# A change to a kernel

A Trainium2 kernel in raw Bass for eight cores. Each change is traced through the code before it is run; then its result is given, and at the end why.

## The inputs

From the reference program:

~~~python
D_MODEL = 1024
BATCH = 1
SEQ = 1024
DEPTH = 1
N_HEADS = 8
HEAD_DIM = 64
ATTN_WIDTH = N_HEADS * HEAD_DIM
IDX_HEADS = 8
IDX_DIM = 64
IDX_SCALE = (IDX_HEADS ** -0.5) * (IDX_DIM ** -0.5)
TOPK_MAX = 256
Q_BLOCK = 128
POOL_WINDOWS = (2, 4, 8, 16)
POOL_GROUPS = len(POOL_WINDOWS)
POOL_WIDTH = 512
POOL_GROUP_WIDTH = POOL_WIDTH // POOL_GROUPS
N_BRANCHES = 2
D_FF = -(-8 * D_MODEL // (3 * 256)) * 256
RMS_EPS = 1e-6
NEG_BIG = -1e30
IN_COLS = (ATTN_WIDTH, HEAD_DIM, HEAD_DIM, IDX_HEADS * IDX_DIM, IDX_DIM, IDX_HEADS,
           POOL_WIDTH, N_BRANCHES * D_MODEL)
D_IN = int(sum(IN_COLS))
IN_SPLITS = [int(c) for c in np.cumsum(IN_COLS)[:-1]]
kernel_name = "hybrid_dsa_pool_gated_block"
_drawn_inputs = setup_inputs
def setup_inputs(seed: int = 0) -> dict:
    key = jax.random.key(seed)
    ks = jax.random.split(key, 16)
    f32 = jnp.float32
    def w(k, shape, fan_in):
        return jax.random.normal(k, shape, f32) * (fan_in ** -0.5)
    def gain(k, shape):
        return 1.0 + 0.02 * jax.random.normal(k, shape, f32)
    L = DEPTH
    return {
        "x": jax.random.normal(ks[0], (BATCH, SEQ, D_MODEL), f32),
        "norm_mix": gain(ks[1], (L, D_MODEL)),
        "w_in": w(ks[2], (L, D_MODEL, D_IN), D_MODEL),
        "q_norm": gain(ks[3], (L, HEAD_DIM)),
        "k_norm": gain(ks[4], (L, HEAD_DIM)),
        "w_pool_group": w(ks[5], (L, POOL_GROUPS, POOL_GROUP_WIDTH, POOL_GROUP_WIDTH), POOL_GROUP_WIDTH),
        "pool_scale": gain(ks[6], (L, POOL_WIDTH)),
        "w_branch_attn": w(ks[7], (L, ATTN_WIDTH, D_MODEL), ATTN_WIDTH),
        "w_branch_pool": w(ks[8], (L, POOL_WIDTH, D_MODEL), POOL_WIDTH),
        "w_out": w(ks[9], (L, D_MODEL, D_MODEL), D_MODEL),
        "norm_ffn": gain(ks[10], (L, D_MODEL)),
        "w_ffn_gate": w(ks[11], (L, D_MODEL, D_FF), D_MODEL),
        "w_ffn_up": w(ks[12], (L, D_MODEL, D_FF), D_MODEL),
        "w_ffn_down": w(ks[13], (L, D_FF, D_MODEL), D_FF),
    }
def setup_inputs(seed=0):
    import zlib
    import numpy as np
    out = dict(_drawn_inputs(seed))
    spreads = {}
    factors = {'q_norm': 8.0, 'k_norm': 8.0, 'pool_scale': 5.833, 'norm_ffn': 4.348}
    for name, (base, spread) in spreads.items():
        noise = np.random.default_rng([zlib.crc32(name.encode()), seed]).standard_normal(out[name].shape)
        drawn = base * np.exp(spread * noise) if base else spread * noise
        out[name] = __import__('jax').numpy.asarray(drawn.astype(out[name].dtype))
    for name, factor in factors.items():
        out[name] = (out[name] * factor).astype(out[name].dtype)
    return out
~~~

## The kernel

This version passes the check below. Parts that the changes do not touch are left out, as marked.

~~~python
from contextlib import ExitStack
import numpy as np
import concourse.bass as bass
from concourse import mybir
F32 = mybir.dt.float32
F32R = mybir.dt.float32r
F16 = mybir.dt.float16
BF16 = mybir.dt.bfloat16
I32 = mybir.dt.int32
U8 = mybir.dt.uint8
ALU = mybir.AluOpType
ACT = mybir.ActivationFunctionType
AX = mybir.AxisListType
CORES = 8
P = 128
S = 1024
D = 1024
KD = D // P
HALF = 512
HD = 64
NH = 8
IH = 8
AW = NH * HD
KA = AW // P
POOL_WINDOWS = (2, 4, 8, 16)
G = len(POOL_WINDOWS)
NT = S // P
# ... lines 28 to 30 left out
KEEP = 256
RMS_EPS = 1e-6
IDX_SCALE = (IH ** -0.5) * (HD ** -0.5)
SLOPES = [2.0 ** (-8.0 * (h + 1) / NH) for h in range(NH)]
# ... lines 35 to 42 stand in the diff
HALO = max(POOL_WINDOWS)
EXT = P + K * HALO
EXT_PARTS = (P, K * HALO)
QI_BANKS = (7, 6, 2, 7)
HG = 2
# ... lines 48 to 53 stand in the diff
C_U = C_WI + IH
# ... lines 55 to 61 stand in the diff
    FFN += ([f"gu{_b + 1}.0", f"gu{_b + 1}.1"] if _b + 1 < NB else []) + [f"down{_b}"]
ITEMS = EARLY + FFN
AT = {name: n for n, name in enumerate(ITEMS)}
# ... lines 65 to 71 stand in the diff
def hybrid_block(nc):
    def given(name, shape):
        return nc.dram_tensor(name, shape, F32, kind="ExternalInput").ap()
    x_tiles = given("x_tiles", [NT, P, KD * P])
    x_ext = given("x_ext", [P, KD * EXT])
    x_rows = given("x_rows", [P, D])
    small_in = given("small", [P, N_SMALL])
    inv_count_in = given("inv_count", [1, G * P])
# ... lines 80 to 84 left out
    with ExitStack() as ctx:
        def sem(name):
            return ctx.enter_context(nc.semaphore(name))
        place = {"at": (nc.sbuf_base + 63) // 64 * 64}
        def sb(name, shape, dt=F32, size=4):
            a = nc.alloc_sbuf_tensor_at(name, shape, dt, offset=place["at"])
            place["at"] += (size * int(np.prod(shape[1:])) + 31) // 32 * 32
            return a
        ring_at = place["at"]
        ring = sb("ring", [P, RING, UNIT])
        after_ring = place["at"]
        place["at"] = ring_at
        ring_lo = sb("ring_lo", [P, RING, UNIT], F32R)
        assert place["at"] == after_ring
        ki_hi, ki_lo = sb("ki_hi", [P, S], F32R), sb("ki_lo", [P, S], F32R)
        qi_st = sb("qi_st", [P, IH, P], F32R)
        scores = sb("scores", [P, S])
        k_hi, k_lo = sb("k_hi", [P, S], F32R), sb("k_lo", [P, S], F32R)
# ... lines 103 to 106 left out
        high = sb("high", [P, HIGH, UNIT], F32R)
        assert place["at"] <= after_high
        place["at"] = after_high
        ident, ones = sb("ident", [P, P]), sb("ones", [P, P])
        small = sb("small_sb", [P, N_SMALL])
# ... lines 112 to 114 left out
        w_group = sb("w_group_sb", [P, G, P])
        kv_nat = sb("kv_nat", [P, NT, 2 * HD])
        ki_dup = sb("ki_dup", [P, NT, 2, HD])
        h_at = place["at"]
        h_t = sb("h_t", [P, KD, EXT])
        key_minus_row = sb("key_minus_row", [P, S])
        after_h = place["at"]
        bias = sb("bias", [P, S], F32R)
# ... lines 123 to 131 stand in the diff
        after_g = place["at"]
        place["at"] = g_at
        ext_sq = sb("ext_sq", [P, KD, EXT])
        assert place["at"] <= after_g
# ... lines 136 to 140 left out
        own_hi, own_lo = sb("own_hi", [P, KD, P], F32R), sb("own_lo", [P, KD, P], F32R)
        assert place["at"] == after_own
        place["at"] = g_at
        gate_hi1 = sb("gate_hi1", [P, UNIT], F32R)
        assert place["at"] == after_g
        place["at"] = after_own
        ms, rs = sb("ms", [P, NT + 1]), sb("rs", [P, NT + 1])
        ssq2 = sb("ssq2", [P, 1])
        ext_sqr, ext_diag = sb("ext_sqr", [P, EXT]), sb("ext_diag", [P, EXT])
# ... lines 150 to 160 stand in the diff
        row_sum, row_inv = sb("row_sum", [P, len(UNITS)]), sb("row_inv", [P, len(UNITS)])
        shared = place["at"]
        x_t = sb("x_t", [P, 4, KD, P])
        w_key = sb("w_key_sb", [P, KD, 3 * HD])
# ... lines 165 to 167 left out
        place["at"] = shared
        kn = sb("kn", [P, NT, 2, HD])
        relu = sb("relu", [P, 2, S])
        q_nat, q_s = sb("q_nat", [P, AW]), sb("q_s", [P, NH, 2, HD])
        q_f = sb("q_f", [P, K, NH, RUN])
        k_f = sb("k_f", [P, S])
        u_pad = sb("u_pad", [P, G, K, HALO + RUN])
        win = [sb(f"win{k}", [P, K, HALO + RUN]) for k in range(2)]
        pooled = sb("pooled", [P, G, P])
        place["at"] = max(place["at"], shared + 4 * (2 * S + 2 * NT * HG * P + KA * P + UNIT))
        pool_t_at = place["at"]
        pool_t = sb("pool_t", [P, G, P])
        indexer_end = place["at"]
        place["at"] = shared
        probs = sb("probs", [P, 2, S])
        probs_t = sb("probs_t", [P, 2, NT, HG, P])
        attn_t = sb("attn_t", [P, KA, P])
# ... lines 185 to 197 stand in the diff
        place["at"] = h_at
        wo_hi3 = sb("wo_hi3", [P, UNIT], F32R)
        assert place["at"] <= after_h
        wo_hi = [high[:, 0, :], wo_hi1[:], high[:, 1, :], wo_hi3[:]]
        place["at"] = shared
# ... lines 203 to 212 left out
        assert place["at"] <= after_h
        y = merged
        x2_sq = g_attn
# ... lines 216 to 223 stand in the diff
        def pair(b):
            return ps[:, b:b + 2, :].rearrange("p b n -> p (b n)")
        def turned(u):
            return pair(4) if UNITS[u][0] > 1 else ps[:, 4 + u % 2, :]
        def chunks(ap, n):
            return ap.rearrange("p (c n) -> p c n", c=n)
        w_landed = [sem(f"w_landed{k}") for k in range(RING)]
        x_landed = [sem(f"x_landed{k}") for k in range(4)]
        weights_used, key_done, sq_done, small_landed = sem("weights_used"), sem("key_done"), sem("sq_done"), sem("small_landed")
        key_landed = [sem(f"key_landed{k}") for k in range(2)]
        ext_landed, wi_landed, own_landed = sem("ext_landed"), sem("wi_landed"), sem("own_landed")
        count_landed, group_landed, y_done, y_stored = sem("count_landed"), sem("group_landed"), sem("y_done"), sem("y_stored")
# ... lines 236 to 243 stand in the diff
        pooled_done, bpool_done, gpool_done, mpool_done = sem("pooled_done"), sem("bpool_done"), sem("gpool_done"), sem("mpool_done")
        sq2_done, ms2_done, rs2_done, kit_done = sem("sq2_done"), sem("ms2_done"), sem("rs2_done"), sem("kit_done")
        kih_done, extsqr_done, sqr_done, qih_done = sem("kih_done"), sem("extsqr_done"), sem("sqr_done"), sem("qih_done")
        is_done, acc_done, relu_done, gq_done = sem("is_done"), sem("acc_done"), sem("relu_done"), sem("gq_done")
        kt_done, qt_done, u_first, group_done = sem("kt_done"), sem("qt_done"), sem("u_first"), sem("group_done")
        pt_done, bp_first, gattn_done, nm_done = sem("pt_done"), sem("bp_first"), sem("gattn_done"), sem("nm_done")
        tp_done, ex_done, pv_done, probst_done = sem("tp_done"), sem("ex_done"), sem("pv_done"), sem("probst_done")
        hi_done, mt_done = sem("hi_done"), sem("mt_done")
        mergedt_done, h2f_done, h2h_done, x2_done = sem("mergedt_done"), sem("h2f_done"), sem("h2h_done"), sem("x2_done")
        act_done, silu_done, actturn_done, acth_done = sem("act_done"), sem("silu_done"), sem("actturn_done"), sem("acth_done")
        ssq_done, wkg_done, extsum_done, ht_done = sem("ssq_done"), sem("wkg_done"), sem("extsum_done"), sem("ht_done")
        wi_done, qil_done, widx_done, kil_done = sem("wi_done"), sem("qil_done"), sem("widx_done"), sem("kil_done")
# ... lines 256 to 266 stand in the diff
        engines = ctx.enter_context(nc.Block())
        def landed(eng, n):
            eng.wait_ge(w_landed[n % RING], 16 * (n // RING + 1))
        def used(eng, name):
            eng.wait_ge(weights_used, AT[name] + 1)
        def wide(name):
            return chunks(ring[:, AT[name] % RING, :], 4)
# ... lines 274 to 312 left out
        def _(pool):
# ... lines 314 to 331 left out
            for j, n in enumerate(EXT_PARTS):
                pool.wait_ge(msext_done, j + 1)
                pool.tensor_tensor(rs_ext[0:n, j:j + 1], ms_ext[0:n, j:j + 1], minus_half[0:n, 0:1],
                                   ALU.pow).then_inc(rsext_done, 1)
            pool.wait_ge(extsq_done, 1)
            pool.wait_ge(small_landed, 16)
            pool.tensor_tensor(h_t[:], h_t[:], small[:, S_GAIN:S_GAIN + KD].unsqueeze(2).broadcast_to([P, KD, EXT]),
# ... lines 339 to 347 stand in the diff
            pool.wait_ge(kms_done, 1)
            pool.tensor_tensor(krs[:], kss[:], minus_half[:, 0:NT], ALU.pow).then_inc(krs_done, 1)
            pool.wait_ge(krs_done, 1)
            for o in range(2):
# ... lines 352 to 373 stand in the diff
            pool.wait_ge(qrs_done, 1)
# ... lines 375 to 380 stand in the diff
                pool.wait_ge(upad_done, 2 * (g + 1))
                src, d, k = u_pad[:, g], 1, 0
                while d < w:
                    pool.tensor_tensor(win[k][:, :, 2 * d - 1:], src[:, :, 2 * d - 1:], src[:, :, d - 1:HALO + RUN - d],
                                       ALU.add).then_inc(win_done, 1)
                    sums += 1
                    pool.wait_ge(win_done, sums)
                    src, d, k = win[k], 2 * d, 1 - k
                pool.tensor_tensor(src[:, :, HALO:], src[:, :, HALO:], chunks(inv_count[:, g, :], K),
                                   ALU.mult).then_inc(win_done, 1)
                sums += 1
                pool.wait_ge(win_done, sums)
                pool.tensor_tensor(chunks(pooled[:, g, :], K), src[:, :, HALO:], u_pad[:, g, :, HALO:],
                                   ALU.subtract).then_inc(pooled_done, 1)
                pool.wait_ge(pooled_done, g + 1)
            for half in range(2):
                cols = slice(half * HALF, (half + 1) * HALF)
# ... lines 398 to 420 stand in the diff
            rstd(1, ssq2[:], ms[:, NT:NT + 1], rs[:, NT:NT + 1], sq2_done, ms2_done, rs2_done, D, minus_half[:, 0:1])
            f = len(FFN) - 1
            slot, part = (N_EARLY + f) % RING, slice(0, UNIT // 2)
            pool.wait_ge(hi_done, f + 1)
            pool.tensor_tensor(ring_lo[:, slot, part], ring[:, slot, part], high[:, (f + 2) % HIGH, part].bitcast(F32),
                               ALU.subtract).then_inc(lastlo_done, 1)
        @engines.scalar
        def _(act):
            def key_out(t):
                act.wait_ge(key_done, t + 1)
                act.wait_ge(rs_done, t + 1)
                src, norm = ps[:, 4 + t % 3, :], rs[:, t:t + 1]
# ... lines 433 to 462 left out
            act.activation(own_hi[:], h_t[:, :, 0:P], ACT.Copy).then_inc(ownhi_done, 1)
            index_keys(1)
            index_queries(1)
            for h in range(IH):
                if h in (2, 4):
                    index_queries(h // 2 + 1)
                act.wait_ge(is_done, h + 1)
# ... lines 470 to 562 stand in the diff
            act.activation(sign_out[:], scores[:], ACT.Sign, scale=-1.0, bias=kept_from[:],
# ... lines 564 to 577 stand in the diff
            def softmax_exp(u):
                W = 2 * P * (UNITS[u][0] + 1)
# ... lines 580 to 582 left out
                act.activation(probs[:, u % 2, 0:W], pair(2 * (u % 2))[:, 0:W], ACT.Exp, bias=neg_max[:, u:u + 1],
                               accum_out=row_sum[:, u:u + 1]).then_inc(ex_done, 1)
# ... lines 585 to 641 left out
        def _(pe):
            def turn(dst, src, n):
                for c in range(n):
                    last = nc.tensor.transpose(dst[:, c * P:(c + 1) * P], src[:, c * P:(c + 1) * P], ident[:])
                return last
            def own(c):
                return h_t[:, c, 0:P]
            def streamed(name, dst, stationary, n=KD):
                for c in range(n):
                    if c % 4 == 0:
                        landed(pe, AT[f"{name}.{c // 4}"])
                    last = nc.tensor.matmul(dst, stationary(c), wide(f"{name}.{c // 4}")[:, c % 4, :],
                                            start=c == 0, stop=c == n - 1)
                    if c % 4 == 3:
                        last.then_inc(weights_used, 1)
# ... lines 657 to 669 stand in the diff
            def narrow(name, dst, cols, moving, last_use):
                for c in range(KD):
                    landed(pe, AT[f"{name}.{c // 4}"])
                    last = nc.tensor.matmul(dst, wide(f"{name}.{c // 4}")[:, c % 4, cols], moving(c),
                                            start=c == 0, stop=c == KD - 1)
                    if last_use and c % 4 == 3:
                        last.then_inc(weights_used, 1)
                return last
# ... lines 678 to 731 left out
            def index_queries(b):
# ... lines 733 to 737 left out
                last = narrow("qi", ps[:, QI_BANKS[b], 0:P], slice(b * P, (b + 1) * P), own, b == IH // 2 - 1)
                if b < IH // 2 - 1:
                    last.then_inc(qi_made, 1)
# ... lines 741 to 744 left out
            for c in range(KD):
                last = nc.tensor.matmul(ps[:, 1, 0:IH], own(c), w_wi[:, c, :], start=c == 0, stop=c == KD - 1)
# ... lines 747 to 757 stand in the diff
                if h >= 2:
                    pe.wait_ge(relu_done, h - 1)
                for half in range(2):
                    if h == 0:
                        pe.wait_ge(kih_done, half + 1)
                        pe.wait_ge(kil_done, half + 1)
                    cols = slice(half * HALF, (half + 1) * HALF)
                    dst = ps[:, 4 * (h % 2) + half, :]
                    nc.tensor.matmul(dst, qi_st[:, h, :], ki_hi[:, cols], start=True, stop=False)
# ... lines 767 to 783 stand in the diff
                    last.then_inc(u_first, 1)
# ... lines 785 to 803 stand in the diff
            def unit(a, u):
                k, g = UNITS[u]
                return a[:, k, g * HPG:(g + 1) * HPG, :].rearrange("p h r -> p (h r)")
            def products(u):
                if u >= 2:
                    pe.wait_ge(ex_done, u - 1)
                for span in spans(u):
                    nc.tensor.matmul(pair(2 * (u % 2))[:, span], unit(q_st, u), k_hi[:, span], start=True, stop=False)
                    nc.tensor.matmul(pair(2 * (u % 2))[:, span], unit(q_st, u), k_lo[:, span], start=False, stop=False)
            def distances(u):
                for span in spans(u):
                    last = nc.tensor.matmul(pair(2 * (u % 2))[:, span], unit(spread, u), bias[:, span], start=False, stop=True)
# ... lines 816 to 823 left out
            def values(i, half):
# ... lines 825 to 830 left out
                for c in range(half * n // 2, (half + 1) * n // 2):
                    last = nc.tensor.matmul(ps[0:HD, VALUE_BANKS[i], 0:HG * P], kv_nat[:, c, HD:2 * HD],
                                            probs_t[:, i % 2, c, :, :].rearrange("p g n -> p (g n)"), start=c == 0, stop=c == n - 1)
                if half:
                    last.then_inc(pv_done, 1)
            def attn_chunk(c):
# ... lines 837 to 843 stand in the diff
            pe.wait_ge(upad_done, 2 * G)
            pe.wait_ge(threshold_done, TOP_BIT + 2)
            branch("bp", 6, 0, lambda c: pool_t[:, c, :]).then_inc(bp_first, 1)
            keep_busy(7, 6)
            pe.wait_ge(spread_done, NH)
            pe.wait_ge(bias_done, 1)
# ... lines 850 to 952 left out
        def _(dve):
# ... lines 954 to 1024 left out
            for h in range(IH):
                if h in (2, 4):
                    index_queries(h // 2 + 1)
                dve.wait_ge(relu_done, h + 1)
                if h:
# ... lines 1030 to 1071 stand in the diff
            nc.vector.tensor_tensor(kept_from[:], threshold[:].bitcast(F32), kept_from[:], ALU.add).then_inc(kept_done, 1)
            dve.wait_ge(kept_done, 2)
            nc.vector.tensor_scalar(equal[:], scores[:], kept_from[:], None, ALU.is_equal).then_inc(select_step, 1)
            dve.wait_ge(select_step, 1)
            nc.vector.tensor_tensor_scan(rank[:], equal[:], equal[:], 0.0, ALU.add, ALU.max).then_inc(select_step, 1)
            dve.wait_ge(select_step, 2)
# ... lines 1078 to 1187 left out
    gate, up, down = np.asarray(w_ffn_gate)[0], np.asarray(w_ffn_up)[0], np.asarray(w_ffn_down)[0]
    cols = {"qi": w[:, C_QI:C_QI + IH * HD], "q": w[:, C_Q:C_Q + AW], "u": w[:, C_U:C_U + G * P],
            "bp": np.asarray(w_branch_pool)[0], "ba": np.asarray(w_branch_attn)[0]}
# ... lines 1191 to 1201 left out
    shared = {
        "x_tiles": np.stack([chunked(rows[t * P:(t + 1) * P].T).reshape(P, KD * P) for t in range(NT)]),
        "w_key": chunked(np.concatenate([w[:, C_K:C_K + 2 * HD], w[:, C_KI:C_KI + HD]], axis=1)),
        "w_wi": chunked(w[:, C_WI:C_WI + IH]),
        "w_group": np.ascontiguousarray(np.asarray(w_pool_group)[0].transpose(1, 0, 2)),
        "w_ring": np.stack([units[name] for name in ITEMS]),
    }
    padded = np.concatenate([np.zeros((HALO, D), rows.dtype), rows])
    twice = [np.concatenate([np.asarray(a)[0]] * 2).reshape(P, 1) for a in (q_norm, k_norm)]
    in_maps, owns = [], []
    for core in range(CORES):
        starts = [k * (S // K) + core * RUN for k in range(K)]
        own = np.concatenate([np.arange(at, at + RUN) for at in starts])
        halos = np.concatenate([padded[at:at + HALO] for at in starts])
        owns.append(own)
        counts = [1.0 / np.minimum(own + 1, width) for width in POOL_WINDOWS]
# ... lines 1218 to 1229 left out
    for core in range(CORES):
        y[owns[core]] = res.results[core]["out"]
    return y.reshape(1, S, D)
~~~

## The check

Each version is built for the chip and then run in the instruction-level simulator with its race detector on. The run must end, and the outputs must be finite and agree with the reference within bounds. A version can fail by a data race, a semaphore race, a deadlock, NaN or inf, wrong values, a read of memory that it has not written, or a refusal by the build. The simulator fills memory that was never written with NaN and refuses most reads of bytes that still belong to an earlier tile.

## Change 1, to the kernel above

~~~diff
--- before.py
+++ after.py
@@ -35,8 +35,9 @@
 MASKED = -3.0e38
 PENALTY = -1e30
 TOP_BIT = 30
-LOW_BITS = 16
-COUNT_SPLIT = S - 2 * KEEP
+SPLIT_COLS = S - 2 * KEEP
+MARK = 8
+QUARTER = HALF // 2
 ONE_STEP = 1.25 * 2.0 ** -24
 K = 4
 RUN = P // K
@@ -48,6 +49,7 @@
 HPG = NH // HG
 UNITS = [(k, g) for k in range(K - 1, -1, -1) for g in range(HG)]
 VALUE_BANKS = (6, 7, 6, 7)
+KEY_BANKS = (3, 6)
 C_Q, C_K, C_V, C_QI = 0, AW, AW + HD, AW + 2 * HD
 C_KI = C_QI + IH * HD
 C_WI = C_KI + HD
@@ -55,7 +57,7 @@
 C_GA = C_U + G * P
 C_GP = C_GA + D
 UNIT = 2048
-EARLY = [f"{name}.{k}" for name in ("qi", "q", "u", "gp0", "gp1", "ga0", "ga1", "bp", "ba") for k in range(2)]
+EARLY = [f"{name}.{k}" for name in ("qi", "q", "u", "gp1", "gp0", "ga0", "ga1", "bp", "ba") for k in range(2)]
 EARLY += [f"wo{j}.{k}" for k in range(2) for j in range(2)]
 FFN = ["gu0.0", "gu0.1"]
 for _b in range(NB):
@@ -65,7 +67,7 @@
 N_EARLY = len(EARLY)
 RING = 11
 WO = ["wo0.0", "wo1.0", "wo0.1", "wo1.1"]
-SPLIT = ["gp0.0", "gp0.1", "ga1.0", "ga1.1"]
+SPLIT = ["gp0.0", "gp0.1"]
 HIGH = 4
 S_GAIN, S_GAIN2, S_GQ, S_GK, S_PSC, S_POS = 0, KD, 2 * KD, 2 * KD + 1, 2 * KD + 2, 2 * KD + 2 + G
 N_SMALL = S_POS + 1
@@ -123,9 +125,6 @@
         match_at = place["at"]
         equal, rank = sb("equal", [P, S], F16, 2), sb("rank", [P, S], F16, 2)
         after_match = place["at"]
-        place["at"] = match_at
-        upper, upper_reached = sb("upper", [P, S], BF16, 2), sb("upper_reached", [P, S], BF16, 2)
-        assert place["at"] == after_match
         reached = sb("reached", [P, S], U8, 1)
         g_at = place["at"]
         g_pool, g_attn = sb("g_pool", [P, D]), sb("g_attn", [P, D])
@@ -150,11 +149,12 @@
         ms_ext, rs_ext = sb("ms_ext", [P, 2]), sb("rs_ext", [P, 2])
         minus_half = sb("minus_half", [P, NH])
         w_idx = sb("w_idx", [P, IH])
-        bit_value, bit_number = sb("bit_value", [P, TOP_BIT + 1], I32), sb("bit_number", [P, TOP_BIT + 1], I32)
+        flip_word = sb("flip_word", [P, 1], I32)
+        flip_mark = flip_word[:].bitcast(U8)[:, 1:2]
         counts, above = sb("counts", [P, 1]), sb("above", [P, 1])
         signs, still_needed, step = sb("signs", [P, 1]), sb("still_needed", [P, 1]), sb("step", [P, 1])
         kept_from = sb("kept_from", [P, 1])
-        flips, threshold, further = (sb(name, [P, 1], I32) for name in ("flips", "threshold", "further"))
+        negative, threshold = (sb(name, [P, 1], I32) for name in ("negative", "threshold"))
         kss, krs = sb("kss", [P, NT]), sb("krs", [P, NT])
         qss, qrs = sb("qss", [P, NH]), sb("qrs", [P, NH])
         row_max, neg_max = sb("row_max", [P, len(UNITS)]), sb("neg_max", [P, len(UNITS)])
@@ -185,13 +185,8 @@
         sign_out = probs[:, 1, :]
         attn_end = place["at"]
         assert key_end >= shared + 4 * (3 * S)
-        place["at"] = shared + 4 * 2 * S
-        relu_hi = sb("relu_hi", [P, UNIT // 2], F32R)
-        first_hi, last_hi = (ap.rearrange("p (c n) -> p c n", c=4) for ap in (high[:, 0, :], gate_hi1[:]))
-        half_hi = [ap.rearrange("p (c n) -> p c n", c=2)
-                   for ap in (qi_st[:].rearrange("p h n -> p (h n)"), relu_hi[:])]
-        gate_hi = [[first_hi[:, c, :] for c in range(4)], [last_hi[:, c, :] for c in range(4)],
-                   [half_hi[c // 2][:, c % 2, :] for c in range(4)], [first_hi[:, c, :] for c in range(4)]]
+        gate_hi = [high[:, 0, :], gate_hi1[:]]
+        q_sq = pooled
         place["at"] = attn_end
         wo_hi1 = sb("wo_hi1", [P, UNIT], F32R)
         wo_end = place["at"]
@@ -216,8 +211,6 @@
         place["at"] = match_at
         junk_k = sb("junk_k", [P, NT, HD])
         assert place["at"] <= after_match
-        junk_q = probs[:, 1, 0:AW].rearrange("p (h n) -> p h n", h=NH)
-        assert AW <= COUNT_SPLIT
         assert max(key_end, indexer_end, wo_end) <= nc.sbuf_usable_end, (
             key_end, indexer_end, wo_end, nc.sbuf_usable_end)
         ps = ctx.enter_context(nc.psum_tensor("ps", [P, 8, HALF], F32))
@@ -236,8 +229,9 @@
         set_up, ones_ready, iota_done, ident_ready = sem("set_up"), sem("ones_ready"), sem("iota_done"), sem("ident_ready")
         ms_done, rs_done, extsq_done, gained = sem("ms_done"), sem("rs_done"), sem("extsq_done"), sem("gained")
         extdiag_done, extrow_done = sem("extdiag_done"), sem("extrow_done")
-        msext_done, rsext_done, bits_ready, kv_done = sem("msext_done"), sem("rsext_done"), sem("bits_ready"), sem("kv_done")
+        msext_done, rsext_done, mark_ready, kv_done = sem("msext_done"), sem("rsext_done"), sem("mark_ready"), sem("kv_done")
         kms_done, krs_done, kn_done, qnat_done = sem("kms_done"), sem("krs_done"), sem("kn_done"), sem("qnat_done")
+        qsum_done = sem("qsum_done")
         qsq_done, qms_done, qrs_done, qs_done = sem("qsq_done"), sem("qms_done"), sem("qrs_done"), sem("qs_done")
         kf_done, kh_done, kl_done, qh_done = sem("kf_done"), sem("kh_done"), sem("kl_done"), sem("qh_done")
         qf_done, ql_done, upad_done, win_done = sem("qf_done"), sem("ql_done"), sem("upad_done"), sem("win_done")
@@ -256,11 +250,12 @@
         spread_done, bias_done, qk_done, attn_done = sem("spread_done"), sem("bias_done"), sem("qk_done"), sem("attn_done")
         ba_first, merged_done, t2_done, lo_done = sem("ba_first"), sem("merged_done"), sem("t2_done"), sem("lo_done")
         h2l_done, actl_done, y_first, masks_done = sem("h2l_done"), sem("actl_done"), sem("y_first"), sem("masks_done")
-        counted, choice_ready, threshold_done, select_step = sem("counted"), sem("choice_ready"), sem("threshold_done"), sem("select_step")
+        counted, flips_done, threshold_done, select_step = sem("counted"), sem("flips_done"), sem("threshold_done"), sem("select_step")
+        signs_counted = sem("signs_counted")
         signs_done, needed_done, step_done = sem("signs_done"), sem("needed_done"), sem("step_done")
         kept_done, qi_made = sem("kept_done"), sem("qi_made")
         normed_done, woh_done, wol_done, mergedl_done = sem("normed_done"), sem("woh_done"), sem("wol_done"), sem("mergedl_done")
-        ownhi_done, ownlo_done, upper_done = sem("ownhi_done"), sem("ownlo_done"), sem("upper_done")
+        ownhi_done, ownlo_done = sem("ownhi_done"), sem("ownlo_done")
         gateh_done, gatel_done = sem("gateh_done"), sem("gatel_done")
         lastlo_done = sem("lastlo_done")
         lg_done, ri_done, gated_done = sem("lg_done"), sem("ri_done"), sem("gated_done")
@@ -339,9 +334,7 @@
                                ALU.mult).then_inc(gained, 1)
             for t in range(2, NT):
                 tile_norm(t)
-            for b in range(TOP_BIT + 1):
-                pool.memset(bit_value[:, b:b + 1], 1 << b).then_inc(bits_ready, 1)
-                pool.memset(bit_number[:, b:b + 1], b).then_inc(bits_ready, 1)
+            pool.memset(flip_word[:], 1 << (MARK - 1)).then_inc(mark_ready, 1)
             pool.wait_ge(kv_done, 3 * NT)
             pool.wait_ge(key_done, NT)
             pool.tensor_scalar(kss[:], kss[:], 1.0 / HD, RMS_EPS, ALU.mult, ALU.add).then_inc(kms_done, 1)
@@ -352,22 +345,27 @@
                 pool.tensor_tensor(kn[:, :, o, :], kv_nat[:, :, 0:HD], krs[:].unsqueeze(2).broadcast_to([P, NT, HD]),
                                    ALU.mult).then_inc(kn_done, 1)
             pool.wait_ge(ownhi_done, 1)
+            pool.wait_ge(acc_done, IH)
             pool.tensor_tensor(own_lo[:], h_t[:, :, 0:P], own_hi[:].bitcast(F32), ALU.subtract).then_inc(ownlo_done, 1)
-            def gate_remainder(n):
+            def gate_parts(n):
                 slot = AT[SPLIT[n]] % RING
-                pool.wait_ge(gateh_done, 4 * (n + 1))
-                if n == 2:
-                    for k in range(2):
-                        part = slice(k * UNIT // 2, (k + 1) * UNIT // 2)
-                        hi = (qi_st[:].rearrange("p h n -> p (h n)"), relu_hi[:])[k]
-                        pool.tensor_tensor(ring_lo[:, slot, part], ring[:, slot, part], hi.bitcast(F32), ALU.subtract).then_inc(gatel_done, 1)
-                else:
-                    hi = gate_hi1[:] if n == 1 else high[:, 0, :]
-                    pool.tensor_tensor(ring_lo[:, slot, :], ring[:, slot, :], hi.bitcast(F32), ALU.subtract).then_inc(gatel_done, 2)
-            gate_remainder(0)
-            gate_remainder(1)
-            pool.wait_ge(qnat_done, 1)
-            pool.wait_ge(qsq_done, NH)
+                landed(pool, AT[SPLIT[n]])
+                pool.tensor_copy(gate_hi[n], ring[:, slot, :]).then_inc(gateh_done, 1)
+                pool.wait_ge(gateh_done, n + 1)
+                pool.tensor_tensor(ring_lo[:, slot, :], ring[:, slot, :], gate_hi[n].bitcast(F32), ALU.subtract).then_inc(gatel_done, 1)
+            pool.wait_ge(is_done, IH)
+            gate_parts(0)
+            pool.wait_ge(qnat_done, 2)
+            pool.tensor_tensor(q_sq[:].rearrange("p g n -> p (g n)"), q_nat[:], q_nat[:], ALU.mult).then_inc(qsq_done, 1)
+            pool.wait_ge(qsq_done, 1)
+            heads = chunks(q_sq[:].rearrange("p g n -> p (g n)"), NH)
+            width = HD // 2
+            while width > 1:
+                pool.tensor_tensor(heads[:, :, 0:width], heads[:, :, 0:width], heads[:, :, width:2 * width], ALU.add).then_inc(qsum_done, 1)
+                pool.wait_ge(qsum_done, HD.bit_length() - width.bit_length())
+                width //= 2
+            pool.tensor_tensor(qss[:], heads[:, :, 0], heads[:, :, 1], ALU.add).then_inc(qsum_done, 1)
+            pool.wait_ge(qsum_done, HD.bit_length() - 1)
             pool.tensor_scalar(qss[:], qss[:], 1.0 / HD, RMS_EPS, ALU.mult, ALU.add).then_inc(qms_done, 1)
             pool.wait_ge(qms_done, 1)
             pool.tensor_tensor(qrs[:], qss[:], minus_half[:, 0:NH], ALU.pow).then_inc(qrs_done, 1)
@@ -375,6 +373,7 @@
             for o in range(2):
                 pool.tensor_tensor(q_s[:, :, o, :], chunks(q_nat[:], NH), qrs[:].unsqueeze(2).broadcast_to([P, NH, HD]),
                                    ALU.mult).then_inc(qs_done, 1)
+            gate_parts(1)
             pool.wait_ge(count_landed, 16)
             sums = 0
             for g, w in enumerate(POOL_WINDOWS):
@@ -398,23 +397,20 @@
                 pool.wait_ge(kf_done, half + 1)
                 pool.wait_ge(kh_done, half + 1)
                 pool.tensor_tensor(k_lo[:, cols], k_f[:, cols], k_hi[:, cols].bitcast(F32), ALU.subtract).then_inc(kl_done, 1)
-            gate_remainder(2)
             pool.wait_ge(qh_done, 2)
             pool.wait_ge(qf_done, 2)
-            pool.wait_ge(gatel_done, 6)
             pool.tensor_tensor(q_st[HD:P], q_f[HD:P], q_st[HD:P].bitcast(F32), ALU.subtract).then_inc(ql_done, 1)
-            pool.wait_ge(ql_done, 1)
-            gate_remainder(3)
             def output_remainder(n):
                 slot = AT[WO[n]] % RING
                 pool.wait_ge(woh_done, n + 1)
                 pool.tensor_tensor(ring_lo[:, slot, :], ring[:, slot, :], wo_hi[n].bitcast(F32), ALU.subtract).then_inc(wol_done, 1)
+            pool.wait_ge(bias_done, 1)
             output_remainder(0)
             output_remainder(1)
+            pool.wait_ge(gpool_done, 4)
             for j in range(2):
                 cols = slice(j * HALF, (j + 1) * HALF)
                 pool.wait_ge(bpool_done, j + 1)
-                pool.wait_ge(gpool_done, j + 1)
                 pool.tensor_tensor(m_pool[:, cols], m_pool[:, cols], g_pool[:, cols], ALU.mult).then_inc(mpool_done, 1)
             output_remainder(2)
             output_remainder(3)
@@ -470,93 +466,63 @@
                 if h >= 2:
                     act.wait_ge(acc_done, h - 1)
                 act.activation(relu[:, h % 2, :], pair(4 * (h % 2)), ACT.Relu).then_inc(relu_done, 1)
-            def round_gate(n, c, count=1):
-                landed(act, AT[SPLIT[n]])
-                for k in range(c, c + count):
-                    act.activation(gate_hi[n][k], wide(SPLIT[n])[:, k, :], ACT.Copy).then_inc(gateh_done, 1)
-            act.wait_ge(is_done, IH)
-            round_gate(0, 0, 4)
-            act.wait_ge(acc_done, IH)
-            act.activation(upper[:], scores[:].bitcast(BF16).rearrange("p (n w) -> p n w", w=2)[:, :, 1],
-                           ACT.Copy).then_inc(upper_done, 1)
-            act.wait_ge(extsqr_done, 1)
-            round_gate(1, 0, 4)
-            def count(n, steps=1):
-                for m in range(n, n + steps):
-                    act.wait_ge(threshold_done, m)
-                    act.activation(sign_out[:, COUNT_SPLIT:], scores[:, COUNT_SPLIT:], ACT.Sign, scale=-1.0,
-                                   bias=threshold[:].bitcast(F32), accum_out=signs[:]).then_inc(counted, 1)
-            def square_head(h):
-                act.activation(junk_q[:, h, :], ps[:, 6, h * HD:(h + 1) * HD], ACT.Square,
-                               accum_out=qss[:, h:h + 1]).then_inc(qsq_done, 1)
-            def pad(g):
-                act.wait_ge(u_first, 1) if g < 2 else used(act, "u.1")
-                src = ps[:, 7 - g // 2, (g % 2) * EXT:(g % 2 + 1) * EXT]
-                act.activation(u_pad[:, g, :, HALO:], chunks(src[:, 0:P], K), ACT.Copy).then_inc(upad_done, 1)
-                act.activation(u_pad[:, g, :, 0:HALO], chunks(src[:, P:EXT], K), ACT.Copy).then_inc(upad_done, 1)
             def keys_high(half):
                 act.wait_ge(kt_done, half + 1)
-                act.activation(k_hi[:, half * HALF:(half + 1) * HALF], ps[:, 2 + half, :], ACT.Copy,
+                act.activation(k_hi[:, half * HALF:(half + 1) * HALF], ps[:, KEY_BANKS[half], :], ACT.Copy,
                                scale=small[:, S_GK:S_GK + 1]).then_inc(kh_done, 1)
             def keys_full(half):
-                act.activation(k_f[:, half * HALF:(half + 1) * HALF], ps[:, 2 + half, :], ACT.Copy,
+                act.activation(k_f[:, half * HALF:(half + 1) * HALF], ps[:, KEY_BANKS[half], :], ACT.Copy,
                                scale=small[:, S_GK:S_GK + 1]).then_inc(kf_done, 1)
+            for half in range(2):
+                keys_high(half)
+                keys_full(half)
+            def count(n):
+                act.wait_ge(threshold_done, n)
+                act.activation(sign_out[:, SPLIT_COLS:], scores[:, SPLIT_COLS:], ACT.Sign, scale=-1.0,
+                               bias=threshold[:].bitcast(F32), accum_out=signs[:]).then_inc(signs_counted, 1)
+            def query_half(half):
+                if half == 0:
+                    used(act, "q.1")
+                cols = slice(half * QUARTER, (half + 1) * QUARTER)
+                act.activation(q_nat[:, cols], ps[:, 2, cols], ACT.Copy).then_inc(qnat_done, 1)
+            def padded(g):
+                return ps[:, 7 - g // 2, (g % 2) * EXT:(g % 2 + 1) * EXT]
+            def pad_rows(g):
+                act.wait_ge(u_first, 1) if g < 2 else used(act, "u.1")
+                act.activation(u_pad[:, g, :, HALO:], chunks(padded(g)[:, 0:P], K), ACT.Copy).then_inc(upad_done, 1)
+            def pad_halo(g):
+                act.activation(u_pad[:, g, :, 0:HALO], chunks(padded(g)[:, P:EXT], K), ACT.Copy).then_inc(upad_done, 1)
             def queries(half):
                 heads = slice(half * HPG, (half + 1) * HPG)
                 return heads, pair(4).rearrange("p (h k r) -> p k h r", h=NH, k=K)[:, :, heads, :]
             def queries_high(half):
                 act.wait_ge(qt_done, 1)
+                act.wait_ge(gq_done, 1)
                 heads, src = queries(half)
                 act.activation(q_st[:, :, heads, :], src, ACT.Copy, scale=gq[:]).then_inc(qh_done, 1)
             def queries_full(half):
                 heads, src = queries(half)
                 act.activation(q_f[HD:P, :, heads, :], src[HD:P], ACT.Copy, scale=gq[HD:P, :]).then_inc(qf_done, 1)
-            def gate(j, name, bank, into, done):
+            def gate(j, name, bank, into, done, cols=slice(0, HALF)):
                 used(act, f"{name}{j}.1")
-                act.activation(into[:, j * HALF:(j + 1) * HALF], ps[:, bank + j, :], ACT.Sigmoid).then_inc(done, 1)
-            used(act, "q.1")
-            act.activation(q_nat[:], ps[:, 6, :], ACT.Copy).then_inc(qnat_done, 1)
-            act.wait_ge(gq_done, 1)
-            for h in range(NH):
-                square_head(h)
-            for half in range(2):
-                keys_high(half)
-                keys_full(half)
-            pad(0)
-            pad(1)
-            round_gate(2, 0, 4)
-            pad(2)
-            pad(3)
-            queries_high(0)
-            queries_high(1)
-            count(16)
-            queries_full(0)
-            count(17)
-            queries_full(1)
-            count(18)
-            used(act, "gp0.0")
-            round_gate(3, 0)
-            count(19)
-            round_gate(3, 1)
-            count(20)
-            gate(0, "gp", 0, g_pool, gpool_done)
-            count(21)
-            round_gate(3, 2)
-            count(22)
-            round_gate(3, 3)
-            count(23, 2)
-            gate(1, "gp", 0, g_pool, gpool_done)
-            count(25)
-            for g in range(G):
-                if g == 0:
-                    act.wait_ge(group_done, 1)
-                act.activation(pool_t[:, g, :], ps[:, 2, g * P:(g + 1) * P], ACT.Copy,
-                               scale=small[:, S_PSC + g:S_PSC + g + 1]).then_inc(pt_done, 1)
-                if g % 2:
-                    count(26 + g // 2)
-            count(28, 2)
-            gate(0, "ga", 4, g_attn, gattn_done)
-            count(30, 2)
+                act.activation(into[:, j * HALF + cols.start:j * HALF + cols.stop], ps[:, bank + j, cols],
+                               ACT.Sigmoid).then_inc(done, 1)
+            quarters = [slice(0, QUARTER), slice(QUARTER, HALF)]
+            beside = {5: lambda: query_half(0), 6: lambda: query_half(1),
+                      17: lambda: queries_high(0), 18: lambda: queries_high(1),
+                      19: lambda: queries_full(0), 20: lambda: queries_full(1),
+                      23: lambda: gate(1, "gp", 0, g_pool, gpool_done, quarters[0]),
+                      24: lambda: gate(1, "gp", 0, g_pool, gpool_done, quarters[1]),
+                      28: lambda: gate(0, "gp", 0, g_pool, gpool_done, quarters[0]),
+                      29: lambda: gate(0, "gp", 0, g_pool, gpool_done, quarters[1])}
+            for n in range(1, TOP_BIT + 2):
+                count(n)
+                if n in beside:
+                    beside[n]()
+                if n in (9, 11, 14, 15):
+                    pad_rows((9, 11, 14, 15).index(n))
+                if n in (10, 12, 15, 16):
+                    pad_halo((10, 12, 15, 16).index(n))
             act.wait_ge(threshold_done, TOP_BIT + 2)
             act.activation(step[:], threshold[:].bitcast(F32), ACT.Abs, scale=ONE_STEP).then_inc(step_done, 1)
             act.wait_ge(kept_done, 2)
@@ -564,14 +530,19 @@
                            accum_out=signs[:]).then_inc(signs_done, 1)
             act.wait_ge(signs_done, 1)
             act.activation(still_needed[:], signs[:], ACT.Copy, scale=0.5, bias=KEEP - S / 2).then_inc(needed_done, 1)
-            gate(1, "ga", 4, g_attn, gattn_done)
+            act.wait_ge(group_done, 1)
+            for g in range(G):
+                act.activation(pool_t[:, g, :], ps[:, 2, g * P:(g + 1) * P], ACT.Copy,
+                               scale=small[:, S_PSC + g:S_PSC + g + 1]).then_inc(pt_done, 1)
             def round_output(n):
                 landed(act, AT[WO[n]])
                 act.activation(wo_hi[n], ring[:, AT[WO[n]] % RING, :], ACT.Copy).then_inc(woh_done, 1)
+            used(act, "gp0.1")
             act.wait_ge(ql_done, 1)
-            act.wait_ge(group_done, 1)
             round_output(0)
+            gate(0, "ga", 4, g_attn, gattn_done)
             round_output(1)
+            gate(1, "ga", 4, g_attn, gattn_done)
             def branch_pool(j):
                 act.wait_ge(bp_first, 1) if j == 0 else used(act, "bp.1")
                 act.activation(m_pool[:, j * HALF:(j + 1) * HALF], ps[:, 6 + j, :], ACT.Copy).then_inc(bpool_done, 1)
@@ -657,13 +628,13 @@
             def streamed_parts(name, dst):
                 for k in range(2):
                     n = SPLIT.index(f"{name}.{k}")
-                    hi, lo = gate_hi[n], chunks(ring_lo[:, AT[SPLIT[n]] % RING, :], 4)
-                    pe.wait_ge(gateh_done, 4 * (n + 1))
+                    hi, lo = (chunks(part, 4) for part in (gate_hi[n], ring_lo[:, AT[SPLIT[n]] % RING, :]))
+                    pe.wait_ge(gateh_done, n + 1)
                     pe.wait_ge(ownlo_done, 1)
                     for c in range(4):
-                        nc.tensor.matmul(dst, own_hi[:, 4 * k + c, :], hi[c], start=k == 0 and c == 0, stop=False)
-                        nc.tensor.matmul(dst, own_lo[:, 4 * k + c, :], hi[c], start=False, stop=False)
-                    pe.wait_ge(gatel_done, 2 * (n + 1))
+                        nc.tensor.matmul(dst, own_hi[:, 4 * k + c, :], hi[:, c, :], start=k == 0 and c == 0, stop=False)
+                        nc.tensor.matmul(dst, own_lo[:, 4 * k + c, :], hi[:, c, :], start=False, stop=False)
+                    pe.wait_ge(gatel_done, n + 1)
                     for c in range(4):
                         last = nc.tensor.matmul(dst, own_hi[:, 4 * k + c, :], lo[:, c, :], start=False, stop=k == 1 and c == 3)
                     last.then_inc(weights_used, 1)
@@ -747,11 +718,20 @@
             last.then_inc(wi_done, 1)
             turn_index_key(NT - 1)
             index_queries(1)
+            def turn_keys():
+                pe.wait_ge(kn_done, 2)
+                for half in range(2):
+                    for c in range(4):
+                        last = nc.tensor.transpose(ps[:, KEY_BANKS[half], c * P:(c + 1) * P],
+                                                   kn[:, 4 * half + c, :, :].rearrange("p a d -> p (a d)"), ident[:])
+                    last.then_inc(kt_done, 1)
             pe.wait_ge(widx_done, 1)
             pe.wait_ge(kv_done, 3 * NT)
             for h in range(IH):
                 if h in (2, 4):
                     index_queries(h // 2 + 1)
+                if h == 6:
+                    turn_keys()
                 if h % 2 == 0:
                     pe.wait_ge(qih_done, h + 2)
                     pe.wait_ge(qil_done, h + 2)
@@ -767,17 +747,11 @@
                     last = nc.tensor.matmul(dst, qi_st[:, h, :], ki_lo[:, cols], start=False, stop=True)
                 last.then_inc(is_done, 1)
             pe.wait_ge(qil_done, IH)
-            streamed("q", ps[:, 6, :], own)
-            pe.wait_ge(kn_done, 2)
-            for half in range(2):
-                for c in range(4):
-                    last = nc.tensor.transpose(ps[:, 2 + half, c * P:(c + 1) * P],
-                                               kn[:, 4 * half + c, :, :].rearrange("p a d -> p (a d)"), ident[:])
-                last.then_inc(kt_done, 1)
+            streamed("q", ps[:, 2, :], own)
             for g in range(G):
                 if g == 2:
-                    pe.wait_ge(qnat_done, 1)
-                    pe.wait_ge(qsq_done, NH)
+                    pe.wait_ge(kh_done, 2)
+                    pe.wait_ge(kf_done, 2)
                 last = narrow("u", ps[:, 7 - g // 2, (g % 2) * EXT:(g % 2 + 1) * EXT], slice(g * P, (g + 1) * P),
                               lambda c: h_t[:, c, :], g == G - 1)
                 if g == 1:
@@ -785,19 +759,17 @@
             pe.wait_ge(qs_done, 2)
             pe.wait_ge(relu_done, IH)
             turn(pair(4), q_s[:].rearrange("p h o d -> p (h o d)"), NH).then_inc(qt_done, 1)
+            streamed("gp1", ps[:, 1, :], own)
             streamed_parts("gp0", ps[:, 0, :])
-            streamed("gp1", ps[:, 1, :], own)
-            pe.wait_ge(kh_done, 2)
-            pe.wait_ge(kf_done, 2)
+            pe.wait_ge(qh_done, 2)
+            pe.wait_ge(qf_done, 2)
+            streamed("ga0", ps[:, 4, :], own)
             pe.wait_ge(group_landed, 16)
             for g in range(G):
                 pe.wait_ge(pooled_done, g + 1)
                 last = nc.tensor.matmul(ps[:, 2, g * P:(g + 1) * P], w_group[:, g, :], pooled[:, g, :], start=True, stop=True)
             last.then_inc(group_done, 1)
-            pe.wait_ge(qh_done, 2)
-            pe.wait_ge(qf_done, 2)
-            streamed("ga0", ps[:, 4, :], own)
-            streamed_parts("ga1", ps[:, 5, :])
+            streamed("ga1", ps[:, 5, :], own)
             def spans(u):
                 W = 2 * P * (UNITS[u][0] + 1)
                 return [slice(at, min(at + HALF, W)) for at in range(0, W, HALF)]
@@ -837,7 +809,7 @@
                 return attn_t[:, c, :]
             pe.wait_ge(kl_done, 2)
             pe.wait_ge(ql_done, 1)
-            pe.wait_ge(gpool_done, 2)
+            pe.wait_ge(gpool_done, 4)
             pe.wait_ge(pt_done, G)
             products(0)
             products(1)
@@ -1030,42 +1002,27 @@
                     dve.wait_ge(acc_done, h)
                 nc.vector.scalar_tensor_tensor(scores[:], relu[:, h % 2, :], w_idx[:, h:h + 1], scores[:],
                                                ALU.mult, ALU.add).then_inc(acc_done, 1)
-            def count_reached(value, compare, into, n):
-                if n:
-                    dve.wait_ge(counted, n)
-                nc.vector.tensor_scalar(reached[:], scores[:], value, 0.0, compare, ALU.add,
+            def count_reached(value, compare, into, n, cols=slice(0, S)):
+                nc.vector.tensor_scalar(reached[:, cols], scores[:, cols], value, 0.0, compare, ALU.add,
                                         accum_out=into[:]).then_inc(counted, 1)
-                dve.wait_ge(counted, n + 1)
+                dve.wait_ge(counted, n)
             dve.wait_ge(acc_done, IH)
-            dve.wait_ge(bits_ready, 2 * (TOP_BIT + 1))
-            count_reached(0.0, ALU.is_ge, counts, 0)
-            nc.vector.tensor_scalar(flips[:], counts[:], float(KEEP), -1.0, ALU.is_lt, ALU.mult).then_inc(choice_ready, 1)
-            dve.wait_ge(choice_ready, 1)
-            nc.vector.tensor_tensor(threshold[:], flips[:], bit_value[:, TOP_BIT:], ALU.bitwise_xor).then_inc(threshold_done, 1)
-            dve.wait_ge(upper_done, 1)
-            for n, b in enumerate(range(TOP_BIT, LOW_BITS - 1, -1), 1):
+            count_reached(0.0, ALU.is_ge, counts, 1)
+            nc.vector.tensor_scalar(negative[:], counts[:], float(KEEP), -1.0, ALU.is_lt, ALU.mult).then_inc(flips_done, 1)
+            dve.wait_ge(flips_done, 1)
+            nc.vector.tensor_scalar(threshold[:], negative[:], 1 << TOP_BIT, None, ALU.bitwise_xor).then_inc(threshold_done, 1)
+            dve.wait_ge(mark_ready, 1)
+            for n, b in enumerate(range(TOP_BIT, -1, -1), 1):
                 dve.wait_ge(threshold_done, n)
-                nc.vector.tensor_scalar(upper_reached[:], upper[:], threshold[:].bitcast(F32), 0.0, ALU.is_ge, ALU.add,
-                                        accum_out=counts[:]).then_inc(counted, 1)
-                nc.vector.tensor_tensor(further[:], threshold[:], bit_value[:, b - 1:b], ALU.bitwise_xor).then_inc(choice_ready, 1)
-                dve.wait_ge(counted, n + 1)
-                nc.vector.tensor_scalar(flips[:], counts[:], float(KEEP), 1.0, ALU.is_lt, ALU.mult).then_inc(choice_ready, 1)
-                dve.wait_ge(choice_ready, 2 * n + 1)
-                nc.vector.scalar_tensor_tensor(threshold[:], flips[:], bit_number[:, b:b + 1], further[:],
-                                               ALU.logical_shift_left, ALU.bitwise_xor).then_inc(threshold_done, 1)
-            for n, b in enumerate(range(LOW_BITS - 1, -1, -1), TOP_BIT - LOW_BITS + 2):
-                dve.wait_ge(threshold_done, n)
-                nc.vector.tensor_scalar(reached[:, 0:COUNT_SPLIT], scores[:, 0:COUNT_SPLIT], threshold[:].bitcast(F32), 0.0,
-                                        ALU.is_ge, ALU.add, accum_out=counts[:]).then_inc(counted, 1)
-                if b:
-                    nc.vector.tensor_tensor(further[:], threshold[:], bit_value[:, b - 1:b], ALU.bitwise_xor).then_inc(choice_ready, 1)
-                dve.wait_ge(counted, 2 * n - (TOP_BIT - LOW_BITS))
-                nc.vector.scalar_tensor_tensor(flips[:], counts[:], 2.0, signs[:], ALU.mult, ALU.is_lt).then_inc(choice_ready, 1)
-                dve.wait_ge(choice_ready, 2 * n + (b > 0))
-                nc.vector.scalar_tensor_tensor(threshold[:], flips[:], bit_number[:, b:b + 1], (further if b else threshold)[:],
-                                               ALU.logical_shift_left, ALU.bitwise_xor).then_inc(threshold_done, 1)
+                count_reached(threshold[:].bitcast(F32), ALU.is_ge, counts, n + 1, slice(0, SPLIT_COLS))
+                dve.wait_ge(signs_counted, n)
+                nc.vector.tensor_scalar(flip_mark, signs[:], 0.5, counts[:], ALU.mult, ALU.is_gt).then_inc(flips_done, 1)
+                dve.wait_ge(flips_done, n + 1)
+                nc.vector.tensor_scalar(threshold[:], flip_word[:], abs(b - MARK), threshold[:],
+                                        ALU.logical_shift_left if b >= MARK else ALU.logical_shift_right,
+                                        ALU.bitwise_xor).then_inc(threshold_done, 1)
             dve.wait_ge(threshold_done, TOP_BIT + 2)
-            count_reached(threshold[:].bitcast(F32), ALU.is_gt, above, TOP_BIT + 2 + LOW_BITS)
+            count_reached(threshold[:].bitcast(F32), ALU.is_gt, above, TOP_BIT + 3)
             dve.wait_ge(step_done, 1)
             nc.vector.scalar_tensor_tensor(kept_from[:], above[:], float(KEEP), step[:], ALU.is_ge, ALU.mult).then_inc(kept_done, 1)
             dve.wait_ge(kept_done, 1)
~~~

### Trace

1. Hunks in order.
 - Constants: LOW_BITS goes; SPLIT_COLS = 1024 − 512 = 512, MARK = 8, QUARTER = 256, KEY_BANKS = (3, 6).
 - EARLY streams gp1 before gp0. SPLIT keeps only gp0.0 and gp0.1.
 - Buffers: `upper`, `bit_value`, `relu_hi` and others go; `flip_word`, `negative` come; `gate_hi = [high[:, 0, :], gate_hi1[:]]`; `q_sq = pooled`.
 - Semaphores: mark_ready, qsum_done, flips_done and signs_counted come; bits_ready, choice_ready and upper_done go.
 - Pool: one memset, `gate_parts`, query squares by folding, later output remainders.
 - ACT: keys first, then 31 counts with `beside` work, gates in quarters.
 - PE: keys turned at h == 6, q into bank 2, gp1 before gp0, ga0 before the group matmuls, ga1 unsplit.
 - DVE: one loop over 31 bits with a flag byte.

2. Bit arithmetic. `pool.memset(flip_word[:], 1 << (MARK - 1))` gives 128; byte 1 is the flag, so the word is 128 or 384.
 - b = 30: shift left 22 gives 1<<29, plus 1<<30 if flagged.
 - b = 8: shift 0 gives 1<<7, plus 1<<8 if flagged.
 - b = 7: shift right 1 gives 64, plus 128 if flagged.
 - b = 0: shift right 8 gives 0, plus 1 if flagged.
 The XOR undoes the trial bit and sets the next. The DVE page says raw-bit mode keeps a 4-byte pointer scalar and an immediate as raw bits, so `threshold[:]` as the second scalar is exact. Closed.

3. Does the flag test mean "fewer than 256 reached"? ACT sums sign(threshold − score) over 512 columns, so the reached count there is 256 − signs/2. The total is below 256 when counts < 0.5·signs, which is what `0.5, counts[:], ALU.mult, ALU.is_gt` computes. A tie counts one half, as in the replaced low-bit loop, and the later `kept_from` step adjusts for it. Sums such as 3e38 plus a trial stay finite: the trial 0xFF7FFFFF is −3.4e38. Closed.

4. Search counts. The first `count_reached` raises counted to 1. n = 1 waits 2, n = 16 waits 17, n = 31 waits 32, and the last waits TOP_BIT + 3 = 33. threshold_done is 1 before the loop and 32 = TOP_BIT + 2 after it. flips_done is waited at 1, then n + 1. ACT runs `count(n)` for n = 1..31, each on threshold_done n, and DVE waits signs_counted n. `signs` is rewritten only after threshold_done n + 1, which follows DVE's read. `sign_out[:, 512:]` lies on relu[:, 0, 512:], and threshold_done 1 follows acc_done 8. Closed.

5. Item order. qi 0–1, q 2–3, u 4–5, gp1 6–7, gp0 8–9, ga0 10–11, ga1 12–13. PE issues q, u, gp1, gp0, ga0, ga1, so weights_used rises in the order that `used` assumes: gp1.1 means ≥ 8 and gp0.1 means ≥ 10. gp0 sits in ring slots 8 and 9. Closed.

6. Keys and queries in PSUM. Bank 6 held query block 1; PE waited qih_done 4 and qil_done 4 at h == 2, before `turn_keys` at h == 6. Bank 2 held block 2, released by qil_done 8 with qih_done 8. u for g = 2 enters bank 6 after `pe.wait_ge(kh_done, 2)` and `kf_done`. The earlier users of bank 3 are on lines left out. Group matmuls enter bank 2 after pooled_done; Pool reached that through qnat_done 2, so ACT's reads are over. ga0 enters bank 4 after qh_done and qf_done. These close as far as printed.

7. Query sums. Widths 32, 16, 8, 4, 2 raise qsum_done to 1..5; the wait is 7 − width.bit_length(): 1 for 32, 5 for 2. The last add makes 6 = HD.bit_length() − 1. `q_sq` is `pooled`, rewritten by the same queue after these waits. Closed.

8. Can it deadlock? ACT's query_half needs q.1, which PE makes without the search. Pool then raises qs_done, PE turns the queries, and ACT at n = 17 meets qt_done. Pool runs `gate_parts(1)` without needing later ACT work, so gp0 finishes and ACT at n = 28 passes used("gp0.1"). gpool_done gets 4 increments for the waits of 4. No cycle in the printed lines.

9. Memory of the split gate. `g_pool, g_attn = sb("g_pool", [P, D]), sb("g_attn", [P, D])` start at g_at: g_pool is floats 0–1023, g_attn 1024–2047. Then `place["at"] = g_at` and `gate_hi1 = sb("gate_hi1", [P, UNIT], F32R)`: floats 0–2047 of the same place. The assertion against after_g agrees. So gate_hi1 covers all of g_pool and g_attn, and `gate_hi[1]` is this buffer, for gp0.1.

10. Who touches these bytes? Pool writes them in `gate_parts(1)` (`pool.tensor_copy(gate_hi[n], ring[:, slot, :])`) and reads them back for the remainder. PE reads them in `streamed_parts("gp0", ...)` at k = 1, chunk c at columns 512c..512c+511. ACT writes g_pool. Previously gp0 came first on PE, so any use of a gate in g_pool followed gp0.1.

11. Now ACT at n = 23 runs `gate(1, "gp", 0, g_pool, gpool_done, quarters[0])`, writing g_pool 512–767, and at n = 24 columns 768–1023. Together that is chunk 1 of gate_hi1. Its wait is `used(act, f"{name}{j}.1")` with gp1.1: weights_used ≥ 8. PE issues `streamed("gp1", ...)` before `streamed_parts("gp0", ...)`, so 8 is reached before any gp0 matmul has to finish.

12. Does another ACT wait before n = 23 cover it? The waits are threshold_done up to 23 (DVE and ACT's own signs), kt_done, q.1, u_first, u.1, qt_done, gq_done. qt_done follows qs_done 2, but `gate_parts(1)` stands after the q_s writes on Pool's queue, so qs_done says nothing of it. DVE's search waits only on acc_done, counted, signs_counted, flips_done, threshold_done and mark_ready, none of which passes through gp0. The first printed ACT wait that covers gp0.1 is used("gp0.1") inside gate(0, ...) at n = 28. The engines are independent and synchronise only through semaphores, as the Trainium skill's architecture overview states.

13. Thus the sigmoid write of g_pool[:, 512:1024] is unordered against Pool's copy into gate_hi1, Pool's read for the remainder, and PE's own_hi and own_lo matmuls on chunk 1. If the sigmoid lands first, the copy erases the gate; if it lands between, PE multiplies by gate values. The suspicion holds.

14. Remaining places. gate(0, "gp") waits on gp0.1 and is safe. `round_output(0)` over high[:, 0, :] follows used("gp0.1"). `round_output(1)` over u_pad, win and pooled follows group_done. The ga gates into g_attn also come after gp0.1. No second fault appears.

15. Forecast: the search, counts and PSUM order hold, but swapping gp1 ahead of gp0 lets ACT write half of g_pool while the same bytes serve as gate_hi1. No semaphore orders the pair on any schedule, so the race detector should report it before the values are compared.

Verdict before the run: it fails with a data race (chance of passing: 6 in 100).

### Result

The version failed with a data race.

~~~text
RaceCondition: Single-core race (core 0)
READ(u_pad_119) without proper synchronization with prior op WRITE(u_pad_119) which is Activation instruction #81, but this READ is only synchronized with Activation instructions through #80.
Prior Instruction I-574 : ACT Activation out=[dt.float32@u_pad_119_set+384:[[768, 128], [48, 4], [1, 16]]] in=[dt.float32@ps_set+3200:[[4096, 128], [1, 64]], 0, 1, 0] func=ActivationFunctionType.Copy  update:S[upad_done]++1
Current Instruction I-365 :  PL TensorTensor wait:S[upad_done]>=6 out=[dt.float32@win0_120_set+1:[[192, 128], [48, 4], [1, 47]]] in=[dt.float32@u_pad_119_set+385:[[768, 128], [48, 4], [1, 47]], dt.float32@u_pad_119_set+384:[[768, 128], [48, 4], [1, 47]]] op=AluOpType.add  update:S[win_done]++1
~~~

## Trying a fix

The READ is Pool's first win0 addition. u_pad offset 384 = 2 · 192 selects g = 2; the prior WRITE reads ps offset 3200 = 6 · 512 + 128, so it is ACT's `pad_halo(2)`. The change's schedule runs rows 3 at n = 15 before halo 2, giving upad_done 5 rows 2, 6 rows 3, 7 halo 2, 8 halo 3. Pool waits for 6, so halo 2 is not covered. The sixth increment must be halo 2; swapping the two tests supplies this while keeping every n and Pool's formula. Separately, step 11's overlap stands: `gate(1, "gp", ...)` writes g_pool over gate_hi1 after weights_used 8, while PE still needs it until 10. Both gp gates should wait for gp0.1, which also implies gp1.1.

~~~diff
--- before.py
+++ after.py
@@ -505,5 +505,5 @@
                 act.activation(q_f[HD:P, :, heads, :], src[HD:P], ACT.Copy, scale=gq[HD:P, :]).then_inc(qf_done, 1)
             def gate(j, name, bank, into, done, cols=slice(0, HALF)):
-                used(act, f"{name}{j}.1")
+                used(act, "gp0.1" if name == "gp" else f"{name}{j}.1")
                 act.activation(into[:, j * HALF + cols.start:j * HALF + cols.stop], ps[:, bank + j, cols],
                                ACT.Sigmoid).then_inc(done, 1)
@@ -520,8 +520,8 @@
                 if n in beside:
                     beside[n]()
+                if n in (10, 12, 15, 16):
+                    pad_halo((10, 12, 15, 16).index(n))
                 if n in (9, 11, 14, 15):
                     pad_rows((9, 11, 14, 15).index(n))
-                if n in (10, 12, 15, 16):
-                    pad_halo((10, 12, 15, 16).index(n))
             act.wait_ge(threshold_done, TOP_BIT + 2)
             act.activation(step[:], threshold[:].bitcast(F32), ACT.Abs, scale=ONE_STEP).then_inc(step_done, 1)
~~~

upad_done now rises in pairs, so Pool's waits for 2, 4, 6 and 8 cover both writes of each group. At weights_used 10, gp0.1's last matmul is complete and had already waited for gatel_done 2, which orders Pool and PE before the sigmoid. The earlier wait adds no cycle, since gp0 needs only Pool work before the padding. No space or total changes. The remaining risk is a further hidden race on left-out lines. Chance of passing: 82 in 100.

The patched version failed with a data race.

~~~text
RaceCondition: Serialization hazard (Pool instruction with Q7 core 4 reading SBUF partitions 64-79 then Pool instruction with Q7 core 0 reading SBUF partitions 64-79): the earlier instruction is Pool instruction #62 and engine Pool is only synchronized with Pool instructions through #60 when the current instruction issues; two Q7 cores both reading, or both writing, the same 16 SBUF partitions at the same time can corrupt data and hang the Pool engine (seen on trn2 hardware). Make the Pool engine wait for the earlier instruction's completion before it issues the current one.
Earlier instruction:
I-393 :  PL TensorTensor wait:S[kh_done]>=2 out=[dt.float32r@k_lo_56_set+512:[[1024, 128], [1, 512]]] in=[dt.float32@k_f_118_set+512:[[1024, 128], [1, 512]], dt.float32@k_hi_55_set+512:[[1024, 128], [1, 512]]] op=AluOpType.subtract  update:S[kl_done]++1
Current instruction:
[cut]
~~~

### A second try, on top of the first

The run shows the u_pad fault gone; the next message is one it hid. Pool #62, I-393, is the second k_lo subtraction, reading k_f and k_hi at columns 512 on 128 partitions, so partitions 64-79 belong to core 4. The current instruction is cut; next in the code is the q_st subtraction on `HD:P`. Cores are counted from its start partition 64, which gives those partitions to core 0. Previously `gate_remainder(2)` and `pool.wait_ge(gatel_done, 6)` stood between; the change removed both, and qh_done and qf_done do not cover #61 and #62. Pool must await kl_done 2 there. The reverse switch, to `output_remainder(0)`, stays covered: ACT awaits ql_done 1 before raising woh_done.

~~~diff
--- before.py
+++ after.py
@@ -400,4 +400,5 @@
             pool.wait_ge(qh_done, 2)
             pool.wait_ge(qf_done, 2)
+            pool.wait_ge(kl_done, 2)
             pool.tensor_tensor(q_st[HD:P], q_f[HD:P], q_st[HD:P].bitcast(F32), ALU.subtract).then_inc(ql_done, 1)
             def output_remainder(n):
~~~

The two k_lo subtractions are the kl_done increments that PE also expects to total 2, and both precede the new wait on Pool's queue. It therefore cannot deadlock and orders Pool behind #62 before q_st starts at partition 64. Afterwards woh_done 1 carries ql_done 1 back to Pool. No buffer moves. A third hidden fault, perhaps in the output weights, remains possible on later lines that neither run reached. Chance of passing: 84 in 100.

The patched version passed the check.

The run confirms that the padding order and the kl_done wait together cure both reported races; the patched version was not run on a chip. The gate wait was never tested alone. It gives up an overlap: from n = 23, ACT waits for gp0.1. "Pool's first win0 addition" is group 2's first; groups 0 and 1 had their own. "a further hidden race on left-out lines" was wrong: the next one lay between printed lines. The second message is cut before its current instruction; that this is the `q_st` subtraction is read from the code, and the passing run bears it out.

## Why change 1 failed

The rule that decides the first fault comes from the code: where one engine's compute instructions raise a semaphore by one each, a wait for at least a count does not by itself cover the increments issued after that count. Before the change `pad(g)` issued rows and halo back to back, so Pool's count for each group covered both writes. A chip could be harmed too: the Trainium skill's architecture overview says engines synchronise only through semaphores, so Pool may add halo bytes that ACT has not yet written.

The second fault has another rule. Pool's queue order does not hold its Q7 cores together, and a compute instruction counts its cores from the start partition of its operand. Before the change the wait on `gatel_done` stood behind work issued after `k_lo` and supplied this. This hazard is real on trn2.

The trace in hindsight. The outcome was right, but not for a reason that a message reports. Steps 9 to 13 decided it, on the `gate_hi1` overlap with `g_pool`. No message names that pair; on the printed lines the fault stands, though no run shows it. The patched version closes it, since the gp gates wait for gp0.1.

Step 14 is false: "No second fault appears." Two appeared, the `upad_done` order and the Pool hazard before the `q_st` subtraction. Step 15's "the search, counts and PSUM order hold" is false for the `upad_done` count. No step counted `upad_done` trip by trip, and none asked what the removed wait on `gatel_done` had protected. Step 6 rested partly on left-out lines.

To carry over. When a change spreads a producer's two increments per group over loop iterations, list the increments in issue order and check that the consumer's count for each group covers both writes of that group, above all in an iteration that runs two of them. When a change removes a wait between two Pool instructions, check whether their operands start at different partitions.
